# A change to a kernel

A Trainium2 kernel in raw Bass. Each change is traced through the code before it is run; then its result is given, and at the end why.

## The inputs

From the reference program:

~~~python
D_MODEL = 1024
BATCH = 1
SEQ = 256
DEPTH = 2
N_MIXERS = 4
D_FF = 2816
EPS = 1e-6
S5_GROUP = 16
S5_GROUPS = D_MODEL // S5_GROUP
S5_STATE = 64
DT_MIN = 1e-3
DT_MAX = 1e-1
CONV_W = 31
GM_CHUNK = 128
GM_E = 2 * D_MODEL
GM_HEADS = 8
HEAD_DIM = 64
AT_HEADS = D_MODEL // HEAD_DIM
PATTERNS = ((128, 1), (512, 4), (2048, 16))
N_PATTERNS = len(PATTERNS)
BLOCK = 128
NUM_BUCKETS = 32
MAX_DISTANCE = 2048
N_A_LAYERS = DEPTH // 2
N_B_LAYERS = DEPTH - N_A_LAYERS
ALPHA = (2.0 * DEPTH) ** 0.25
BETA = (8.0 * DEPTH) ** -0.25
LN_EPS = 1e-5
NEG_INF = -1e30
RET_HEADS = 4
RET_QK_DIM = D_MODEL // RET_HEADS
RET_V_DIM = 2 * D_MODEL // RET_HEADS
RET_CHUNK = 128
RET_IN = 2 * RET_HEADS * RET_QK_DIM + 2 * RET_HEADS * RET_V_DIM
NSA_HEADS = 16
NSA_GROUPS = 4
NSA_REP = NSA_HEADS // NSA_GROUPS
NSA_HEAD_DIM = D_MODEL // NSA_HEADS
N_BRANCH = 3
CMP_STRIDE = 16
CMP_LEN = 2 * CMP_STRIDE
CMP_HIDDEN = 256
SLC_BLOCK = 64
SLC_TOPK = 16
WINDOW = 512
Q_BLOCK = 128
PEER_HEADS = 8
def setup_inputs(seed=0):
    out = dict(first_inputs(seed))
    for name, value in second_inputs(seed + 1).items():
        if name != "x":
            out[name + "_2"] = value
    return out
def setup_inputs(seed=0):
    import zlib
    import numpy as np
    out = dict(_drawn_inputs(seed))
    spreads = {}
    factors = {'s5_a_re': 200.0,
     's5_b_glu': 8.0,
     'cv_b_in': 6.198,
     'cv_dw_b': 3.854,
     'cv_ln_b': 6.541,
     'cv_b_out': 4.499,
     'ada_b_2': 3.247,
     'kv_ada_b_2': 29.218,
     'cmp_pe_2': 8.0,
     'cmp_b1_2': 64.0,
     's5_a_im': 15.884,
     's5_log_dt': 15.933,
     's5_b_re': 23.762,
     's5_b_im': 24.406,
     's5_c_re': 23.658,
     's5_c_im': 24.693}
    for name, (base, spread) in spreads.items():
        noise = np.random.default_rng([zlib.crc32(name.encode()), seed]).standard_normal(out[name].shape)
        drawn = base * np.exp(spread * noise) if base else spread * noise
        out[name] = jnp.asarray(drawn.astype(out[name].dtype))
    for name, factor in factors.items():
        out[name] = (out[name] * factor).astype(out[name].dtype)
    return out
~~~

## The kernel

This version passes the check below. Parts that the changes do not touch are left out, as marked.

~~~python
from contextlib import ExitStack, contextmanager, nullcontext
import numpy as np
import concourse.bass as bass
from concourse import mybir
ALU = mybir.AluOpType
ACT = mybir.ActivationFunctionType
AX = mybir.AxisListType
F32 = mybir.dt.float32
F32R = mybir.dt.float32r
U32 = mybir.dt.uint32
I32 = mybir.dt.int32
P = 128
D = 1024
KC = D // P
T = 256
TT = T // P
FF = 2816
TILE = 1024
RING = 4
HALVES = 8
AHEAD = 2
# ... lines 22 to 32 left out
PH, PK, PTOP = 8, 128, 16
ON_VECTOR, ON_GPSIMD, ON_SCALAR = (0, 1), (2,), (3,)
HELD = 40
# ... lines 36 to 45 left out
STATE, GH = 64, 16
ST = D // GH * STATE // P
# ... lines 48 to 68 left out
class Ring:
    def __init__(self, k, total):
        self.k, self.total = k, total
        self.landed = [k.nc.alloc_semaphore(f"landed{j}") for j in range(RING)]
        self.hi_done = k.nc.alloc_semaphore("hi_done")
        self.lo_done = k.nc.alloc_semaphore("lo_done")
        self.used = k.nc.alloc_semaphore("used")
        self.early = k.nc.alloc_semaphore("early")
        self.issued = self.next = self.n_early = self.split_to = 0
    def take(self, n):
        first = self.next
# ... lines 80 to 89 left out
    def split_hi(self, act, n, i=0, halves=(0, 1)):
        act.wait_ge(self.landed[n % RING], 16 * (n // RING + 1) + 16 * i)
        for half in halves:
            if not known(i) or n >= HALVES // 2:
                act.wait_ge(self.used, 2 * n + half - HALVES + 1 + 2 * RING * i)
            act.activation(self.part(n, half, 0), self.raw(n, half), ACT.Copy).then_inc(self.hi_done, 1)
# ... lines 96 to 106 left out
    def stream(self, sp, early=(), late=(), before_late=None):
# ... lines 108 to 112 left out
        def load(n, i=0):
            if not known(i) or n >= RING:
                sp.wait_ge(self.lo_done, 2 * (n - RING) + 2 + 2 * RING * i)
            sp.dma_start(self.k.ring[:, n % RING, :], self.k.dram["wts"][n + i * RING]).then_inc(self.landed[n % RING], 16)
# ... lines 117 to 132 left out
            n += 1
        self.issued = end
        if early or late:
            sp.wait_ge(self.early, self.n_early)
# ... lines 137 to 152 stand in the diff
            nc.gpsimd.sem_clear(range(numbers[begin], numbers[at - 1] + 1))
# ... lines 154 to 160 stand in the diff
    def done(self, ins):
        ins.then_inc(self.sem, 1)
        self.n += 1
# ... lines 164 to 178 left out
        first = full * unroll
    else:
        first = unroll
    for f in range(first, n):
        body(f, f % unroll, f // unroll)
def col(k, name, i):
    at = COLS[name]
    return k.cols[:, at + i:at + i + 1] if known(i) else k.cols[:, bass.ds(i + at, 1)]
def bc(ap, shape):
    return ap.broadcast_to(shape)
def rows_to_columns(k, src):
    with stage(k, "turned hi") as (s, block):
        @block.sync
        def _(sp):
            k.w.stream(sp)
        @block.tensor
        def _(pe):
            for c2 in range(KC // 2):
                for c in (2 * c2, 2 * c2 + 1):
                    for tt in range(TT):
                        at = (c % 2) * T + tt * P
                        last = pe.transpose(k.ps[:, 4 + c2, at:at + P], src[:, tt, c * P:(c + 1) * P], k.ident[:, :])
                last.then_inc(s["turned"], 1)
        two = lambda ap: ap.rearrange("p (c t) -> p c t", c=2)
        @block.scalar
        def _(act):
            for c2 in range(KC // 2):
                act.wait_ge(s["turned"], c2 + 1)
                act.activation(k.hT[:, 0, 2 * c2:2 * c2 + 2, :], two(k.ps[:, 4 + c2, :]), ACT.Copy).then_inc(s["hi"], 1)
        @block.vector
        def _(v):
            for c2 in range(KC // 2):
                v.wait_ge(s["hi"], c2 + 1)
                v.tensor_tensor(k.hT[:, 1, 2 * c2:2 * c2 + 2, :], two(k.ps[:, 4 + c2, :]),
                                k.hT[:, 0, 2 * c2:2 * c2 + 2, :].bitcast(F32), ALU.subtract)
# ... lines 214 to 217 left out
        def _(sp):
            k.w.stream(sp)
        @block.scalar
        def _(act):
            for h in range(2):
                c = slice(h * n // 2, (h + 1) * n // 2)
                act.activation(dst[0][:, c], src[:, c], ACT.Copy).then_inc(s["hi"], 1)
        @block.vector
        def _(v):
            for h in range(2):
                c = slice(h * n // 2, (h + 1) * n // 2)
                v.wait_ge(s["hi"], h + 1)
                v.tensor_tensor(dst[1][:, c], src[:, c], dst[0][:, c].bitcast(F32), ALU.subtract)
# ... lines 231 to 236 left out
class LastNorm:
    def __init__(self, k, gate, ln_g, ln_b, out):
        self.k, self.gate, self.ln_g, self.ln_b, self.out = k, gate, ln_g, ln_b, out
    def leave(self, s, block, last):
# ... lines 241 to 248 left out
        def _(sp):
            sp.dma_start(k.row[:, 0, :], k.dram["rows"][ROWS[ln_g]]).then_inc(s["g_in"], 16)
            sp.dma_start(k.row[:, 1, :], k.dram["rows"][ROWS[ln_b]]).then_inc(s["b_in"], 16)
            for n, (tt, cols) in enumerate(pieces):
                sp.wait_ge(s["l_normed"], n + 1)
                sp.dma_start(rows[:, tt, cols], k.x[:, tt, cols]).then_inc(s["out_done"], 16)
            sp.wait_ge(s["out_done"], 16 * len(pieces))
        @block.scalar
        def _(act):
            for tt in range(TT):
                act.wait_ge(s["l_moments"], tt + 1)
                act.activation(root(tt), aggr(tt)[:, 1:2], ACT.Sqrt, bias=k.eps[:, 2:3]).then_inc(s["l_rooted"], 1)
# ... lines 261 to 304 left out
class Leaving:
    def __init__(self, k, s, last):
        self.k, self.s, self.last = k, s, last
# ... lines 308 to 317 left out
class PostNorm:
    def __init__(self, k, s, leaving, coef, biased=False):
        self.k, self.s, self.leaving, self.coef, self.biased = k, s, leaving, coef, biased
# ... lines 321 to 359 left out
        for cols in halves:
# ... lines 361 to 363 left out
class Entry:
    sems = "e_biased e_gained e_squared e_rooted e_updated e_normed e_turned e_hi e_lo e_dve"
    def __init__(self, k, pre, post=False, coef=1.0, bias=False):
        self.k, self.pre, self.post, self.coef, self.bias, self.more = k, pre, post, coef, bias, None
        self.left = self.splits_first = False
    bank = (0, 1, 2, 2, 3, 3, 7, 7)
# ... lines 370 to 376 left out
        at = norm.at
# ... lines 378 to 407 left out
        def _(pe):
            leaving.warm(pe, LEAVE_WARM)
    def enter_left(self, s, block, first, done):
        k, pre = self.k, self.pre
        root, inv = k.stat[:, 15:16], k.stat[:, 17:18]
        @block.scalar
        def _(act):
            for kc in range(KC):
                act.wait_ge(s["e_turned"], self.banks(kc))
                act.activation(k.hT[:, 0, kc, :], self.turned(kc), ACT.Copy, scale=col(k, "norm_pre", pre * KC + kc)).then_inc(s["e_hi"], 1)
        @block.vector
        def _(v):
            st = Steps(v, s["e_dve"])
            st.link(v.reciprocal(inv, root))
            for cols in IN_HALVES:
                v.tensor_scalar(k.tmp[:, 1, cols], k.x[:, 1, cols], inv, None, ALU.mult).then_inc(s["e_normed"], 1)
            for kc in range(KC):
                v.wait_ge(s["e_hi"], self.of_bank(kc))
                v.scalar_tensor_tensor(k.hT[:, 1, kc, :], self.turned(kc), col(k, "norm_pre", pre * KC + kc),
                                       k.hT[:, 0, kc, :].bitcast(F32), ALU.mult, ALU.subtract).then_inc(s["e_lo"], 1)
        @block.tensor
        def _(pe):
            for kc in range(KC):
                pe.transpose(self.turned(kc)[:, 0:P], k.tmp[:, 0, kc * P:(kc + 1) * P], k.ident[:, :])
            for kc in range(KC):
                pe.wait_ge(s["e_normed"], 1 + kc // (KC // 2))
                last = pe.transpose(self.turned(kc)[:, P:T], k.tmp[:, 1, kc * P:(kc + 1) * P], k.ident[:, :])
                if self.of_bank(kc) == kc + 1:
                    last.then_inc(s["e_turned"], 1)
# ... lines 437 to 440 left out
    def enter(self, s, block, first, done):
# ... lines 442 to 444 left out
        k, post, pre = self.k, self.post, self.pre
# ... lines 446 to 450 left out
        bank = (0, 1, 2, 2, 3, 3, 7, 7)
        turned = lambda kc: k.ps[:, bank[kc], (kc % 2) * T:(kc % 2) * T + T]
# ... lines 453 to 455 left out
        def _(act):
# ... lines 457 to 476 left out
            for kc in range(KC):
                act.wait_ge(s["e_turned"], banks(kc))
                act.activation(k.hT[:, 0, kc, :], turned(kc), ACT.Copy, scale=col(k, "norm_pre", pre * KC + kc)).then_inc(s["e_hi"], 1)
        @block.vector
        def _(v):
# ... lines 482 to 513 left out
            for kc in range(KC):
                v.wait_ge(s["e_hi"], of_bank(kc))
                v.scalar_tensor_tensor(k.hT[:, 1, kc, :], turned(kc), col(k, "norm_pre", pre * KC + kc),
                                       k.hT[:, 0, kc, :].bitcast(F32), ALU.mult, ALU.subtract).then_inc(s["e_lo"], 1)
        @block.tensor
        def _(pe):
            warm(k, pe, first, WARM if post else 0)
            for tt in range(TT):
                pe.wait_ge(s["e_normed"], tt + 1)
                for kc in range(KC):
                    last = pe.transpose(turned(kc)[:, tt * P:(tt + 1) * P], k.tmp[:, tt, kc * P:(kc + 1) * P], k.ident[:, :])
# ... lines 525 to 533 stand in the diff
        junk = k.ps[:, 4:6, :].rearrange("p b n -> p (b n)")
# ... lines 535 to 550 stand in the diff
            for tt in range(TT):
                v.wait_ge(s["e_rooted"], tt + 1)
                st.link(v.reciprocal(inv(tt), root(tt)))
                v.tensor_scalar(k.tmp[:, tt, :], k.x[:, tt, :], inv(tt), None, ALU.mult).then_inc(s["e_normed"], 1)
            k.w.split_lo(v, first)
            for kc in range(KC):
# ... lines 557 to 564 stand in the diff
                    last = pe.transpose(self.turned(kc)[:, tt * P:(tt + 1) * P], k.tmp[:, tt, kc * P:(kc + 1) * P], k.ident[:, :])
                    if tt == TT - 1 and self.of_bank(kc) == kc + 1:
                        last.then_inc(s["e_turned"], 1)
def ln_row(k, n):
    return k.big[:, 28672 + 1024 * n:29696 + 1024 * n]
def ln_loads(k, gate, which=None):
    loads = [(ln_row(k, 0), bc(k.mod_rows[gate:gate + 1, :], [P, D]))]
    if which:
        loads += [(ln_row(k, 1), k.dram["rows"][ROWS["ln_g" + which]]), (ln_row(k, 2), k.dram["rows"][ROWS["ln_b" + which]])]
    return loads
class ModEntry:
    sems = "e_gained e_squared e_rooted e_updated e_inverse e_normed e_turned e_value e_odd e_hi e_lo e_dve e_rows"
    def __init__(self, k, norm, ln=True, coef=1.0, more=None):
        self.k, self.norm, self.ln, self.coef, self.more = k, norm, ln, coef, more
        self.left = False
    def leave(self, s, block, last, stored=None):
# ... lines 581 to 631 left out
        def _(pe):
            leaving.warm(pe, LEAVE_WARM)
            if self.ln:
                pe.wait_ge(s["l_normed"], 1)
                for kc in range(KC):
                    pe.transpose(self.turned(kc)[:, 0:P], k.x[:, 0, kc * P:(kc + 1) * P], k.ident[:, :])
    def turned(self, kc):
        at = kc // 2 % 2 * T
# ... lines 640 to 642 left out
    def enter(self, s, block, first, done):
# ... lines 644 to 687 left out
        def _(v):
# ... lines 689 to 732 left out
            for kc in range(KC):
# ... lines 734 to 738 left out
                v.tensor_tensor(k.hT[:, 1, kc, :], self.value(kc), k.hT[:, 0, kc, :].bitcast(F32), ALU.subtract).then_inc(s["e_lo"], 1)
# ... lines 740 to 770 left out
class SplitEntry:
    sems = "e_sum e_func e_hi e_lo"
# ... lines 773 to 775 left out
    def __init__(self, k, src, other=None, cleared=()):
        self.k, self.src, self.other, self.more, self.cleared = k, src, other, None, cleared
    def enter(self, s, block, first, done):
        k, src, other = self.k, self.src, self.other
        @block.gpsimd
        def _(pool):
            for tile in self.cleared:
                pool.memset(tile, 0.0)
# ... lines 784 to 797 left out
        def _(v):
# ... lines 799 to 803 left out
            for kc in range(KC):
# ... lines 805 to 807 left out
                v.tensor_tensor(k.hT[:, 1, kc, :], src[:, kc, :], k.hT[:, 0, kc, :].bitcast(F32), ALU.subtract).then_inc(s["e_lo"], 1)
GIVEN = 2
class GivenEntry(SplitEntry):
# ... lines 811 to 813 left out
    def enter(self, s, block, first, done):
        k, src = self.k, self.src
        @block.scalar
        def _(act):
            for kc in range(GIVEN, KC):
                act.activation(k.hT[:, 0, kc, :], src[:, kc, :], ACT.Copy).then_inc(s["e_hi"], 1)
        @block.vector
        def _(v):
            for kc in range(GIVEN, KC):
                v.wait_ge(s["e_hi"], kc + 1 - GIVEN)
                v.tensor_tensor(k.hT[:, 1, kc, :], src[:, kc, :], k.hT[:, 0, kc, :].bitcast(F32), ALU.subtract).then_inc(s["e_lo"], 1)
# ... lines 825 to 828 left out
def splitting(k, block, first, n, after=None, act_first=None, entry=None, ahead=0, beside=None, leave=None, root=True):
# ... lines 830 to 876 left out
def entering_products(k, pe, n, high, low, s):
# ... lines 878 to 891 left out
    for t in range(2):
        for kc in range(KC):
            pe.wait_ge(s["e_lo"], kc + 1)
# ... lines 895 to 923 left out
        for tt in range(TT):
# ... lines 925 to 927 left out
    for tt in range(TT):
        for at, (n, lhsT, gated) in enumerate(tiles):
# ... lines 930 to 941 left out
    def part(at, tt, half, used=False):
# ... lines 943 to 959 left out
def project_columns(k, n, evacuate, early=(), entry=None, ahead=0, finish=None, root=True):
    first = k.w.take(n)
    with stage(k, "stored " + (entry.sems if entry else "")) as (s, block):
# ... lines 963 to 965 left out
        def _(sp):
            k.w.stream(sp, early)
# ... lines 968 to 990 left out
        beside = finished if finish else (lambda v, f: entry.rows(v, s, f)) if isinstance(entry, ModEntry) else None
        splitting(k, block, first, n, after, entry=entry, ahead=ahead, beside=beside, root=root)
def project_rows(k, groups=1, evacuate=None, start=True, stop=True, ahead=0, late=(), entry=None, beside=None, leave=None, behind=None):
    n = KC * groups
    first = k.w.take(n)
    part = entry.part if entry else lambda kc, lo: k.hT[:, lo, kc, :]
    names = "stored beside " + (entry.sems if entry else "") + (LEAVE_SEMS if leave else "") + (behind.sems if behind else "")
    with stage(k, names) as (s, block):
# ... lines 999 to 1001 left out
        def _(sp):
            k.w.stream(sp, (), late)
        @block.tensor
        def _(pe):
            for f in range(n - 2 if leave else n):
# ... lines 1007 to 1009 left out
                if entry and f >= entry.given:
                    pe.wait_ge(s["e_lo"], f + 1 - entry.given)
# ... lines 1012 to 1029 left out
        splitting(k, block, first, n, after if evacuate else None, ahead=ahead, entry=entry,
                  beside=beside and (lambda v, f: beside(v, s["beside"], f)), leave=leave, root=not behind)
# ... lines 1032 to 1035 left out
class ModAccumulation:
    sems = "mod_bias mod_used mod_landed0 mod_landed1 mod_landed2 mod_landed3"
    def __init__(self, k, first_row, rows, at):
        self.k, self.row, self.rows, self.n = k, first_row, rows, KC * rows
        self.acc = [k.big[:, at + D * r:at + D * r + D] for r in range(rows)]
        self.issued = self.summed = 0
    def tile(self, m):
        at = MOD_AT + D * (m % MOD_BUFS)
        return self.k.big[:, at:at + D]
    def load(self, act, s):
# ... lines 1046 to 1049 left out
        if m % KC == 0:
            act.dma_start(self.acc[m // KC], self.k.dram["mod_bias"][self.row + m // KC]).then_inc(s["mod_bias"], 16)
        if m >= MOD_BUFS:
            act.wait_ge(s["mod_used"], m - MOD_BUFS + 1)
        act.dma_start(self.tile(m), self.k.dram["mod_wts"][self.row * KC + m]).then_inc(s[f"mod_landed{m % MOD_BUFS}"], 16)
# ... lines 1055 to 1082 left out
class ModSums:
    def __init__(self, k, parts, kept, bank, norms, s):
        self.k, self.kept, self.bank, self.norms, self.s = k, kept, bank, norms, s
        self.rows = [(p.row + r, p.acc[r]) for p in parts for r in range(p.rows)]
        self.gates = [(n, row) for n, (row, acc) in enumerate(self.rows) if row in GATES]
        self.first = self.rows[0][0]
# ... lines 1089 to 1120 left out
    def columns(self, act):
        k, n_rows = self.k, len(self.rows)
        act.wait_ge(self.s["m_turned"], 1)
        turned = k.ps[:, self.bank:self.bank + 2, :].rearrange("p b n -> p (b n)").rearrange("p (c g n) -> p n g c", c=KC, g=MOD_GROUPS)
        cols = k.mod_cols[:, KC * self.first:KC * (self.first + n_rows)].rearrange("p (n c) -> p n c", c=KC)
# ... lines 1126 to 1147 left out
class HeldUps:
    def __init__(self, k, n, func, dst, bank, s):
        self.k, self.n, self.func, self.dst, self.bank, self.s = k, n, func, dst, bank, s
        self.first = k.w.take(n)
# ... lines 1152 to 1170 left out
def held_downs(k, items, src, s, block, lo_in_order, summed, ready, gelus, weights):
    first = k.w.take(items)
    k.w.split_to = first + items + AHEAD
    @block.sync
    def _(sp):
        k.w.stream(sp)
    @block.tensor
    def _(pe):
        def item(f, j, i):
            if known(f) and f == 0:
                summed(pe)
            pe.wait_ge(s["held"], f + 1)
            row_product(k, pe, first + j, lambda tt, half: k.ps[:, 2 * tt + half, :],
                        lambda lo, tt: k.gatedT[:, j % 2, lo, tt * P:(tt + 1) * P], known(f) and f == 0, False, i)
        rounds(pe, items, RING, item)
    @block.scalar
    def _(act):
        def item(f, j, i):
            if known(f):
                gelus(act, f)
            k.w.split_hi(act, first + j + AHEAD, i)
        rounds(act, items, RING, item)
    @block.vector
    def _(v):
        def item(f, j, i):
            k.w.split_lo(v, first + j + AHEAD, i)
            if known(f):
                weights(v, f)
        lo_in_order(v)
        rounds(v, items, RING, item)
    @block.gpsimd
    def _(pool):
        def item(f, j):
# ... lines 1204 to 1207 left out
            pool.tensor_tensor(k.gatedT[:, j % 2, 0, :], a, bc(k.iota[:, 0:1], [P, T]), ALU.subtract).then_inc(s["held_hi"], 1)
# ... lines 1209 to 1213 left out
def gated_mlp(k, items, ups, func, factor, early=(), start=True, beside=None, entry=None, ahead=0, late=(), paired=True, within=None, ready=None, leave=None):
# ... lines 1215 to 1221 left out
    first = k.w.take(n_tiles)
# ... lines 1223 to 1227 left out
    names = ["activated multiplied gated_hi gated" + (" low_out up_sum" if paired else "") + (LEAVE_SEMS + " last_hi last_lo" if leave else "")] + [x.sems for x in (beside, entry) if x]
    with (nullcontext(within) if within else stage(k, " ".join(names))) as (s, block):
# ... lines 1230 to 1234 left out
        def _(sp):
            if beside:
                beside.loads(sp, s)
            k.w.stream(sp, early, late)
# ... lines 1239 to 1241 left out
        def _(pe):
            def up(f, j, n, i):
                if not known(f) or f >= deep:
                    pe.wait_ge(s["up_sum" if paired else "multiplied"], f - deep + 1)
# ... lines 1246 to 1333 left out
        def _(act):
# ... lines 1335 to 1349 left out
            def close(f, j):
                act.wait_ge(s["up_sum"], f + 1)
                act.activation(k.acted[:, j % 2, :], k.acted[:, j % 2, :], func).then_inc(s["activated"], 1)
# ... lines 1353 to 1381 left out
        def _(pool):
            def item(f, j, i):
# ... lines 1384 to 1388 left out
                pool.tensor_tensor(k.gatedT[:, j % 2, 0, :], k.acted[:, j % 2, :], bc(k.iota[:, 0:1], [P, T]),
# ... lines 1390 to 1393 left out
                if beside and known(f):
                    beside.clear(pool, s, f)
# ... lines 1396 to 1398 left out
def ffn(k, i, j, entry, leave, early=(), beside=None, ahead=AHEAD, paired=True):
    factor = (lambda f, j: k.other[:, j % 2, :]) if paired else (lambda f, j: k.ps[:, 4 + j % 4, T:2 * T])
    gated_mlp(k, FF // P, 2, ACT.Silu, factor, early, beside=beside, entry=entry, ahead=ahead,
              late=row_loads(k, f"post{i}{2 * j}") if ahead else (), paired=paired, leave=leave)
(A_RE, A_IM, DT, S5_MAG, TH, RED, KQ, SINH, COS, SIN, AB_RE, AB_IM, NR_, DEN, T0, T1, T2, T3, F_RE, F_IM) = range(20)
POW, FKR, PWR = 20, 30, 38
def s5_par(k):
    return k.big[:, 2048:2048 + 64 * ST].rearrange("p (n s) -> p n s", s=ST)
class ScanLayout:
    def __init__(self, k):
        big = k.big
        of_tiles = lambda at: big[:, at:at + 4096].rearrange("p (s m) -> p s m", s=ST)
        self.into = [of_tiles(2048 + 4096 * n) for n in range(2)]
        self.turned = [of_tiles(10240 + 4096 * n) for n in range(2)]
        self.outof = [of_tiles(18432 + 4096 * n) for n in range(2)]
        self.cos, self.sin = (big[:, 26624 + 2048 * n:28672 + 2048 * n].rearrange("p (s q) -> p s q", s=ST) for n in range(2))
        self.cx = [big[:, 30720 + 1024 * n:31744 + 1024 * n].rearrange("p (s h) -> p s h", s=ST) for n in range(2)]
# ... lines 1416 to 1418 left out
        self.chunks = k.tmp[:, :, :].rearrange("p a n -> p (a n)").rearrange("p (s q) -> p s q", s=ST)
        self.mag4 = k.gain[:, :, :, :].rearrange("p a b c -> p (a b c)")[:, 0:ST]
        picks = k.pickT[:, :, :].rearrange("p a n -> p (a n)")
        acted = k.acted[:, :, :].rearrange("p b t -> p (b t)")
        self.skip = [acted, picks[:, 0:512]]
        self.mult = picks[:, 512:768]
        self.work = [big[:, 2048 + 512 * g:2560 + 512 * g] for g in range(8)]
# ... lines 1426 to 1434 stand in the diff
        self.sums = [[big[:, 8192 + 1024 * b + 512 * n:8704 + 1024 * b + 512 * n].rearrange("p (s h) -> p s h", s=ST) for n in range(2)]
                     for b in range(2)]
        self.prod = big[:, 6144:7168].rearrange("p (s q) -> p s q", s=ST)
        blocks_of = lambda dst, slot: [(dst, slot + GH * h, h) for h in range(2)]
        self.places = ([blocks_of(self.at.turned, 32 * (STEP - 1 - n)) for n in range(STEP)] +
                       [blocks_of(self.at.outof, 32 * n) for n in range(STEP)])
        self.pieces = None
    def loads(self, sp, s):
        for m, dst in enumerate(self.bc_in):
            sp.dma_start(dst, self.k.dram["s5_bc"][m]).then_inc(s["bc_in"], 16)
    def clear(self, pool, s, f):
        for m, at, begin, end in ((0, 0, 16, 28), (1, 0, 28, 32), (1, 1, 0, 8), (2, 1, 8, 20), (3, 1, 20, 32)):
            if m == f:
                pool.memset(self.at.outof[at][:, begin:end, :], 0.0).then_inc(s["zeroed"], 1)
    BEGIN = 2
    def scalar(self, act, n, s):
# ... lines 1451 to 1456 stand in the diff
                if n == self.FIRST + self.PACE * b + 5 + part:
                    self.place(act, s, b, part)
        if n == 3:
# ... lines 1460 to 1465 stand in the diff
                act.activation(self.at.cx[1][ps, :, cs], self.bc_in[3][ps], ACT.Copy, scale=-1.0)
        if n == 1:
            act.wait_ge(s["red"], 1)
            act.activation(par[:, S5_MAG, :], par[:, S5_MAG, :], ACT.Exp).then_inc(s["mag_exp"], 1)
        elif n == 2:
            act.wait_ge(s["red"], 2)
            act.activation(par[:, SIN, :], par[:, RED, :], ACT.Sin).then_inc(s["sines"], 1)
            act.activation(par[:, SINH, :], par[:, RED, :], ACT.Sin, scale=0.5).then_inc(s["sines"], 1)
# ... lines 1474 to 1479 left out
        for dst, at, h in self.places[b]:
# ... lines 1481 to 1491 left out
    def work(self, v, s):
        k, par, at = self.k, self.par, self.at
        st = Steps(v, s["table"])
        q = lambda n: par[:, n, :]
        tt = lambda o, a, b, op: st.link(v.tensor_tensor(q(o), q(a), q(b), op))
# ... lines 1497 to 1614 left out
def s5(k, entry, leave):
    at = ScanLayout(k)
    into, turned, outof, inner, chunks = at.into, at.turned, at.outof, at.inner, at.chunks
    cols_of = lambda name, n: k.cols[:, COLS[name]:COLS[name] + n]
    first = k.w.take(KC)
# ... lines 1620 to 1630 left out
    with stage(k, "stored g_turned g_act g_dve moved " + entry.sems) as (s, block):
# ... lines 1632 to 1634 left out
        def _(sp):
            k.w.stream(sp)
# ... lines 1637 to 1660 left out
        splitting(k, block, first, KC, after, entry=entry, ahead=AHEAD)
# ... lines 1662 to 1665 left out
        def _(act):
            act.wait_ge(s["stored"], KC)
            for n in range(0, 16, 2):
                act.wait_ge(s["g_turned"], n + 1)
                act.activation(*put(n), ACT.Copy).then_inc(s["g_act"], 1)
                act.activation(*moves(KC - 2)[n], ACT.Copy)
        @block.vector
        def _(v):
            v.wait_ge(s["stored"], KC)
            for n in range(1, 16, 2):
                v.wait_ge(s["g_turned"], n + 1)
                v.tensor_copy(*put(n)).then_inc(s["g_dve"], 1)
                v.tensor_copy(*moves(KC - 2)[n])
# ... lines 1679 to 1692 left out
    with stage(k, "v_ready v_read dve mult_ready zed by_sin s_real s_ready m_ready m_zeroed m_stored y_ready y_read y_hi") as (s, block):
        @block.sync
        def _(sp):
            k.w.stream(sp)
        @block.tensor
        def _(pe):
# ... lines 1699 to 1709 left out
            def outputs(g):
# ... lines 1711 to 1716 left out
                for r in range(STEP):
                    cols = slice(32 * r, 32 * r + 32)
# ... lines 1719 to 1828 left out
    first = k.w.take(KC)
# ... lines 1830 to 1832 left out
        def _(sp):
            k.w.stream(sp)
        @block.tensor
        def _(pe):
            for f in range(KC):
                if f >= 4:
                    pe.wait_ge(s["stored"], f - 3)
                column_product(k, pe, first + f, k.ps[:, 4 + f % 4, 0:T])
# ... lines 1841 to 1894 left out
    first = k.w.take(n_tiles)
# ... lines 1896 to 1903 left out
        def _(sp):
            def gated(sp):
                sp.wait_ge(s["gated_v"], len(CONV_VECTOR))
                sp.wait_ge(s["gated_p"], len(CONV_GPSIMD + CONV_TENSOR))
            k.w.stream(sp, (), row_loads(k, "post11", "cv_b_out"), gated)
            mod.stored(sp)
# ... lines 1910 to 2114 left out
def retention(k, mods, entry, leave):
# ... lines 2116 to 2126 left out
    def store(act, g, tt, h, ps):
        cols = slice((g % 2) * 1024 + h * 512, (g % 2) * 1024 + h * 512 + 512)
# ... lines 2129 to 2149 left out
class RetentionScores:
    sems = " scored decayed"
    def __init__(self, k, qk, dec, prob, heads, evacuated=0):
        self.k, self.qk, self.dec, self.prob, self.heads, self.evacuated = k, qk, dec, prob, heads, evacuated
# ... lines 2154 to 2172 left out
        def _(v):
            for n in range(len(self.heads)):
                self.decay(v, s, n)
def retention_core(k, mods, qk, val, gate, dec, prob, leave):
# ... lines 2177 to 2180 left out
    first = k.w.take(n_tiles)
# ... lines 2182 to 2187 left out
    bank = lambda h, tt: 4 + 2 * (h % 2) + tt
# ... lines 2189 to 2192 left out
    with stage(k, names + LEAVE_SEMS) as (s, block):
# ... lines 2194 to 2196 left out
        def _(sp):
            k.w.stream(sp, (), ln_loads(k, 2, "00"))
            mod.stored(sp)
        @block.tensor
        def _(pe):
            def attend(h):
# ... lines 2203 to 2205 left out
                cols = slice(512 * h, 512 * h + 512)
# ... lines 2207 to 2284 left out
        def _(pool):
            mod.gpsimd(pool)
            for f in range(AHEAD, n_tiles + AHEAD):
                k.w.split_lo(pool, first + f)
# ... lines 2289 to 2328 left out
def peer(k, layer, entry, late, ahead, leave):
# ... lines 2330 to 2349 left out
    W = big.rearrange("p (i t) -> p i t", i=PK)
# ... lines 2351 to 2355 left out
    iota = k.ps[:, 7, 0:P]
    with stage(k, PEER_SEMS) as (s, block):
        beside = HeldUps(k, HELD, func, W[:, PK - HELD:, :], 6, s)
        extra = k.w.take(EXTRA)
        @block.sync
        def _(sp):
            k.w.stream(sp)
        @block.gpsimd
        def _(pool):
            beside.lo_parts(pool, AHEAD, HELD + AHEAD)
# ... lines 2366 to 2605 left out
def shared_kv(k, entry):
# ... lines 2607 to 2623 left out
    first = k.w.take(4)
    with stage(k, "blocked") as (s, block):
        @block.sync
        def _(sp):
            k.w.stream(sp)
# ... lines 2629 to 2646 left out
        def beside(v, f):
            for m in range(6 * f - 6, 6 * f) if 1 <= f <= 2 else range(12, 16) if f == 3 else ():
                blocked(v, 1, m)
        splitting(k, block, first, 4, after, ahead=AHEAD, beside=beside, root=False)
        @block.gpsimd
        def _(pool):
            for m in range(16):
                blocked(pool, 0, m)
    first = k.w.take(8)
    k.w.split_to = first + 8 + AHEAD
    blocks = lambda lo, c: part(k, lo, 32, NB)[:, 16 * c:16 * c + 16, :]
    NB = NG * NCMP
    with stage(k, "blocks_hi blocks_lo w2_in rows turned gelued spread zeroed multiplied") as (s, block):
        @block.sync
        def _(sp):
            sp.dma_start(w2k, k.dram["cmp_w2k"]).then_inc(s["w2_in"], 16)
            sp.dma_start(w2v, k.dram["cmp_w2v"]).then_inc(s["w2_in"], 16)
            k.w.stream(sp)
# ... lines 2665 to 2694 left out
        def _(act):
            for c in range(2):
                act.activation(blocks(0, c), blk[:, c], ACT.Copy).then_inc(s["blocks_hi"], 1)
# ... lines 2698 to 2715 left out
        def _(v):
            for c in range(2):
                v.wait_ge(s["blocks_hi"], c + 1)
                v.tensor_tensor(blocks(1, c), blk[:, c], blocks(0, c).bitcast(F32), ALU.subtract).then_inc(s["blocks_lo"], 1)
# ... lines 2720 to 2737 left out
def nsa(k, leave):
# ... lines 2739 to 2782 left out
    with stage(k, names) as (s, block):
        @block.sync
        def _(sp):
            k.w.stream(sp)
        @block.tensor
        def _(pe):
# ... lines 2789 to 2837 left out
            def values(p):
# ... lines 2839 to 2960 left out
        def _(pool):
# ... lines 2962 to 2967 left out
            def early(fours):
# ... lines 2969 to 2971 left out
                pool.tensor_tensor(hi, src, bc(k.iota[:, 0:1].unsqueeze(2), [P, 4, P]), ALU.subtract).then_inc(s["early_hi"], 1)
# ... lines 2973 to 3042 left out
def build(nc, dram, out, total):
    with ExitStack() as ctx:
        def sb(name, shape, dt=F32):
# ... lines 3046 to 3052 stand in the diff
        k.parts = sb("parts", [P, HALVES, 2, HALF], F32R)
        k.tmp = sb("tmp", [P, TT, D])
        k.big_t = sb("big", [P, PK * T])
        k.big = k.big_t[:, :]
        k.ident = sb("ident", [P, P])
        k.iota = sb("iota", [P, P])
# ... lines 3059 to 3062 left out
        k.cols = sb("cols", [P, NCOLS])
# ... lines 3064 to 3069 left out
        k.ps = ctx.enter_context(nc.psum_tensor("ps", [P, 8, 512], F32))
        k.row = k.big[:, 24576:26624].rearrange("p (a n) -> p a n", a=2)
        k.w = Ring(k, total)
        k.mod_rows = nc.dram_tensor("mod_rows", (14, D), F32).ap()
        k.kT = k.big[:, 16384:17408].rearrange("p (c t) -> p c t", c=4)
# ... lines 3075 to 3081 stand in the diff
                for n in (A_RE, A_IM, DT):
# ... lines 3083 to 3118 stand in the diff
            lambda: peer(k, 0, to_peer0, ln_loads(k, 5, "01"), AHEAD, to_kv),
            lambda: (shared_kv(k, to_kv), nsa(k, to_peer1)),
            lambda: peer(k, 1, to_peer1, ln_loads(k, 13), 0, LastNorm(k, ln_row(k, 0), "ln_g11", "ln_b11", out)),
        ]
# ... lines 3123 to 3135 left out
def lay_out(a):
# ... lines 3137 to 3156 left out
    both = column_tiles(a["cv_w_in"][0])
# ... lines 3158 to 3179 left out
    def cols(vec):
# ... lines 3181 to 3194 left out
    s5_par = np.stack([states(a["s5_a_re"]), states(a["s5_a_im"]), states(np.repeat(a["s5_log_dt"].reshape(-1), STATE))])
# ... lines 3196 to 3218 left out
        "x_in": a["x"].reshape(T, D), "wts": np.stack(tiles), "mod_wts": mod_tiles, "cols_in": np.concatenate(parts, axis=1),
# ... lines 3220 to 3225 left out
def program(nc, mybir, arrays):
    dram = {n: nc.dram_tensor(n, v.shape, mybir.dt.from_np(v.dtype), kind="ExternalInput").ap() for n, v in arrays.items()}
# ... lines 3228 to 3238 left out
~~~

## The check

Each version is built for the chip and then run in the instruction-level simulator with its race detector on. The run must end, and the outputs must be finite and agree with the reference within bounds. A version can fail by a data race, a semaphore race, a deadlock, NaN or inf, wrong values, a read of memory that it has not written, or a refusal by the build. The simulator fills memory that was never written with NaN and refuses most reads of bytes that still belong to an earlier tile.

## Change 1, to the kernel above

~~~diff
--- before.py
+++ after.py
@@ -137,16 +137,23 @@
     def split_before(self, first):
         return max(0, self.split_to - first)
 @contextmanager
-def stage(k, names):
+def stage(k, names, on=False):
     nc = k.nc
     k.stages += 1
     sems = {n: nc.alloc_semaphore(f"{n}_{k.stages}") for n in names.split()}
-    with nc.Block(no_gpsimd_drain=True) as block:
-        yield sems, block
-        @block.gpsimd
-        def _(pool):
-            pool.drain()
-    numbers = sorted(x.num for x in sems.values())
+    k.opened += list(sems.values())
+    if k.block is None:
+        k.blocks = ExitStack()
+        k.block = k.blocks.enter_context(nc.Block(no_gpsimd_drain=True))
+    yield sems, k.block
+    if on:
+        return
+    @k.block.gpsimd
+    def _(pool):
+        pool.drain()
+    k.blocks.close()
+    k.block, sems, k.opened = None, k.opened, []
+    numbers = sorted(x.num for x in sems)
     begin = 0
     for at in range(1, len(numbers) + 1):
         if at == len(numbers) or numbers[at] != numbers[at - 1] + 1:
@@ -154,7 +161,7 @@
             begin = at
     for x in k.cleared:
         nc.release_semaphore(x)
-    k.cleared = list(sems.values())
+    k.cleared = sems
 class Steps:
     def __init__(self, eng, sem):
         self.eng, self.sem, self.n = eng, sem, 0
@@ -525,9 +532,9 @@
                     if tt == TT - 1 and of_bank(kc) == kc + 1:
                         last.then_inc(s["e_turned"], 1)
 class FirstEntry(Entry):
-    def __init__(self, k, pre):
+    def __init__(self, k, pre, landed):
         super().__init__(k, pre)
-        self.splits_first = True
+        self.splits_first, self.landed = True, landed
     def enter(self, s, block, first, done):
         k, pre = self.k, self.pre
         mean, root, inv = (lambda tt, at=at: k.stat[:, at + tt:at + tt + 1] for at in (2, 6, 10))
@@ -535,16 +542,17 @@
         @block.scalar
         def _(act):
             for tt in range(TT):
+                act.wait_ge(self.landed[f"x{tt}_in"], 16)
                 act.activation(junk, k.x[:, tt, :], ACT.Square, scale=1.0 / 32, accum_out=mean(tt)).then_inc(s["e_squared"], 1)
                 act.wait_ge(s["e_squared"], tt + 1)
                 act.activation(root(tt), mean(tt), ACT.Sqrt, bias=k.eps[:, 0:1]).then_inc(s["e_rooted"], 1)
             k.w.split_hi(act, first)
-            k.w.split_hi(act, first + 1, halves=(0,))
+            act.wait_ge(self.landed["cols_in"], 16)
             for kc in range(KC):
                 act.wait_ge(s["e_turned"], self.banks(kc))
                 act.activation(k.hT[:, 0, kc, :], self.turned(kc), ACT.Copy, scale=col(k, "norm_pre", pre * KC + kc)).then_inc(s["e_hi"], 1)
                 if kc == KC - 1:
-                    k.w.split_hi(act, first + 1, halves=(1,))
+                    k.w.split_hi(act, first + 1)
         @block.vector
         def _(v):
             st = Steps(v, s["e_dve"])
@@ -557,8 +565,17 @@
                 v.wait_ge(s["e_hi"], self.of_bank(kc))
                 v.scalar_tensor_tensor(k.hT[:, 1, kc, :], self.turned(kc), col(k, "norm_pre", pre * KC + kc),
                                        k.hT[:, 0, kc, :].bitcast(F32), ALU.mult, ALU.subtract).then_inc(s["e_lo"], 1)
+        @block.gpsimd
+        def _(pool):
+            at = ScanLayout(k)
+            pool.wait_ge(s["e_lo"], KC)
+            for m in (at.turned[0][:, ST // 2:ST], at.turned[1]):
+                pool.memset(m, 0.0)
+            pool.memset(at.outof[0][:, 0:ST // 2, :], 0.0).then_inc(self.landed["cleared"], 1)
+            pool.wait_ge(self.landed["iota_in"], 16)
         @block.tensor
         def _(pe):
+            pe.wait_ge(self.landed["ident_in"], 16)
             for tt in range(TT):
                 pe.wait_ge(s["e_normed"], tt + 1)
                 for kc in range(KC):
@@ -1426,9 +1443,9 @@
         self.z = [big[:, 6144 + 512 * g:6656 + 512 * g] for g in range(8)]
 class ScanTables:
     sems = "bc_in dt_exp mag_exp red sines zeroed table summed placed"
-    def __init__(self, k):
+    def __init__(self, k, landed):
         big = k.big
-        self.k, self.par, self.at = k, s5_par(k), ScanLayout(k)
+        self.k, self.par, self.at, self.landed = k, s5_par(k), ScanLayout(k), landed
         self.bc_in = [big[:, 4096 + 512 * n:4608 + 512 * n].rearrange("p (s h) -> p s h", s=ST) for n in range(4)]
         self.terms = [big[:, 6144 + 1024 * n:7168 + 1024 * n].rearrange("p (n s h) -> p n s h", n=2, s=ST) for n in range(2)]
         self.pairs = [big[:, 4096 + 1024 * n:5120 + 1024 * n].rearrange("p (n s h) -> p n s h", n=2, s=ST) for n in range(2)]
@@ -1451,6 +1468,7 @@
         par = self.par
         n -= self.BEGIN
         if n == 0:
+            act.wait_ge(self.landed["par_in"], 48)
             act.activation(par[:, DT, :], par[:, DT, :], ACT.Exp).then_inc(s["dt_exp"], 1)
         for b in range(2 * STEP):
             for part in range(2):
@@ -1460,6 +1478,7 @@
             k = self.k
             act.activation(k.c_act[:, :], k.cols[:, COLS["c"]:COLS["c"] + KC], ACT.Silu)
             act.wait_ge(s["bc_in"], 64)
+            act.wait_ge(self.landed["cleared"], 1)
             for h in range(2):
                 ps, cs = slice(64 * h, 64 * h + 64), slice(GH * h, GH * h + GH)
                 act.activation(self.at.cx[0][ps, :, cs], self.bc_in[2][ps], ACT.Copy)
@@ -3046,7 +3065,7 @@
             return ctx.enter_context(nc.sbuf_tensor(name, shape, dt))
         k = Kernel()
         k.nc, k.stages, k.dram = nc, 0, dram
-        k.cleared = []
+        k.cleared, k.opened, k.block = [], [], None
         k.ring = sb("ring", [P, RING, TILE])
         k.x = sb("x", [P, TT, D])
         k.hT = sb("hT", [P, 2, KC, T], F32R)
@@ -3075,7 +3094,8 @@
         k.val = k.big[:, 15360:16384].rearrange("p (c n) -> p c n", c=TT)
         k.kcT = k.big[:, 15104:15164]
         k.vc = k.big[:, 14848:15104]
-        with stage(k, "in_ par_in eps_in") as (s, block):
+        with stage(k, "x0_in x1_in cols_in ident_in iota_in par_in eps_in cleared", on=True) as (landed, block):
+            s = landed
             @block.scalar
             def _(act):
                 par = s5_par(k)
@@ -3083,36 +3103,33 @@
                     act.dma_start(par[:, n, :], dram["s5_par"][n]).then_inc(s["par_in"], 16)
                 act.wait_ge(s["eps_in"], 1)
                 load_root_table(k, act)
-                act.wait_ge(s["par_in"], 48)
             @block.vector
             def _(v):
                 v.memset(k.eps[:, 0:1], EPS).then_inc(s["eps_in"], 1)
                 v.memset(k.select[:, 0:MOD_ROWS - 1], 0.0)
                 v.memset(k.select[:, MOD_ROWS - 1:MOD_ROWS], 1.0)
                 v.memset(k.select[:, MOD_ROWS:], 0.0)
-                for m in (*ScanLayout(k).cx, ScanLayout(k).turned[0]):
-                    v.memset(m, 0.0)
                 v.memset(k.eps[:, 1:2], 4 * EPS)
                 v.memset(k.eps[:, 2:3], LN_EPS)
             @block.gpsimd
             def _(pool):
-                pool.memset(ScanLayout(k).turned[1], 0.0)
-                pool.memset(ScanLayout(k).outof[0][:, 0:ST // 2, :], 0.0)
+                for m in (*ScanLayout(k).cx, ScanLayout(k).turned[0][:, 0:ST // 2]):
+                    pool.memset(m, 0.0)
             @block.sync
             def _(sp):
-                sp.dma_start(k.x[:, :, :], k.dram["x_in"].rearrange("(a p) n -> p a n", p=P)).then_inc(s["in_"], 16)
-                sp.dma_start(k.cols[:, :], k.dram["cols_in"]).then_inc(s["in_"], 16)
-                sp.dma_start(k.ident[:, :], k.dram["ident_in"]).then_inc(s["in_"], 16)
-                sp.dma_start(k.iota[:, :], k.dram["iota_in"]).then_inc(s["in_"], 16)
+                for tt in range(TT):
+                    sp.dma_start(k.x[:, tt, :], k.dram["x_in"][tt * P:(tt + 1) * P]).then_inc(s[f"x{tt}_in"], 16)
+                sp.dma_start(k.ident[:, :], k.dram["ident_in"]).then_inc(s["ident_in"], 16)
+                sp.dma_start(k.cols[:, :], k.dram["cols_in"]).then_inc(s["cols_in"], 16)
                 k.w.stream(sp)
-                sp.wait_ge(s["in_"], 64)
+                sp.dma_start(k.iota[:, :], k.dram["iota_in"]).then_inc(s["iota_in"], 16)
         mods = [ModAccumulation(k, *rows) for rows in (MOD_FFN01, MOD_FFN10, MOD_FFN11)]
         to_s5, to_ffn01, to_ffn10, to_conv = Entry(k, 1, True, 0.5), Entry(k, 2, True), Entry(k, 3, True, 0.5), Entry(k, 4, True, 0.5)
         to_ffn11, to_ret = Entry(k, 5, True, bias=True), ModEntry(k, N_RET, ln=False, coef=0.5)
         to_peer0 = ModEntry(k, N_PEER0)
         to_kv, to_peer1 = ModEntry(k, N_KV, more=(N_NSA, other_columns(k))), ModEntry(k, N_PEER1)
         steps = [
-            lambda: ffn(k, 0, 0, FirstEntry(k, 0), to_s5, beside=ScanTables(k), paired=False), lambda: s5(k, to_s5, to_ffn01),
+            lambda: ffn(k, 0, 0, FirstEntry(k, 0, landed), to_s5, beside=ScanTables(k, landed), paired=False), lambda: s5(k, to_s5, to_ffn01),
             lambda: ffn(k, 0, 1, to_ffn01, to_ffn10, beside=mods[0]),
             lambda: ffn(k, 1, 0, to_ffn10, to_conv, beside=mods[1]), lambda: conv(k, mods[:2], to_conv, to_ffn11),
             lambda: ffn(k, 1, 1, to_ffn11, to_ret, beside=mods[2]), lambda: retention(k, mods[2:], to_ret, to_peer0),
~~~

### Trace

1. The hunks, in order.
 - `stage` gains `on`; `k.opened`, `k.block` and `k.blocks` keep one Block and a list of semaphores open over two stages.
 - `k.cleared = sems` is now a list.
 - `FirstEntry` takes `landed`. Scalar waits on `x{tt}_in` and `cols_in`, and both halves of tile `first + 1` split after the last `e_hi`. A gpsimd body clears `turned[0][:, 16:32]`, `turned[1]` and `outof[0][:, 0:16]`, increments `cleared` and waits for `iota_in`. PE waits for `ident_in`.
 - `ScanTables` takes `landed`; scalar waits for `par_in` 48 and `cleared` 1.
 - `build`: the first stage stays open, `x` comes in two DMAs, the `in_` and `par_in` waits go, and the `cx` and `turned[0][:, 0:16]` memsets move to gpsimd.

2. Lifetime of the block. The first stage finds `k.block` None, opens a Block, yields and returns at `if on: return`. The ffn stage finds `k.block` set, adds its semaphores to `k.opened` and yields the same block. On exit it drains pool, closes the stack, and rebinds `k.block, sems, k.opened = None, k.opened, []`. The right side is evaluated first, so `sems` is the full list. The `landed` dict is a separate object and survives. `x.num for x in sems` iterates semaphores, as does the later `for x in k.cleared`. Each semaphore is in the list once, and its clear comes after the block, beyond every wait on it. A third stage opens a fresh Block.

3. Number of semaphores. The first stage had 3 and now has 8, cleared with the ffn's set. The stage after holds 8 more unreleased ones at most; later, larger stages such as peer do not see them. Whether the total reaches the limit cannot be formed, but the growth is confined to the early stages.

4. Order of the bodies on one engine. Does the new gpsimd body come before the pool items that read `k.iota`? In `gated_mlp` the scalar activations and PE up products need the `hT` that `enter` makes. `enter` must therefore be registered before the bodies at `def _(pe)` and `def _(act)`, and the pool item body stands after both. `enter` registers all its engines in one call. The iota wait precedes `pool.tensor_tensor(... bc(k.iota[:, 0:1] ...))`.

5. `x`. SP issues `k.x[:, tt, :]` from `x_in[tt * P:(tt + 1) * P]`, [128, 1024] on both sides, the same mapping as `(a p) n -> p a n`. Scalar waits `x0_in` 16, squares, then `x1_in` 16. Vector reads `k.x[:, tt, :]` after `e_rooted` tt+1, which follows that wait. Each semaphore has one DMA, so 16 is the full count. The leaving code comes after these in the chain.

6. `cols`. Scalar waits `cols_in` before its first `col(...)`. Vector's `col` read follows `e_hi` from that scalar activation. `k.c_act` is read from `cols` on scalar later in the same queue. `ident`: PE waits before its first transpose, and all later PE transposes follow in its queue.

7. `eps` and `select`. Column 0 is guarded by `eps_in` 1, on scalar, before the `Sqrt`. Column 1 (`4 * EPS`) would need an order too if the leaving code of this ffn, which now shares the block, read it. What would order it? Vector's memset precedes its `tensor_scalar` with `e_normed`; PE waits for that, then increments `e_turned`; scalar waits for `e_turned`. The Trainium skill, in its TensorE page, says ScalarE and VectorE are strict FIFO, and the DVE page adds that the next op does not start until the pipe empties. It warns that adjacent DVE ops may still read stale data; here a semaphore wait and several vector ops, including the linked reciprocal, lie between. `select` is not read by the printed code of this ffn.

8. `par`. Three DMAs on scalar's queue share `par_in`; 48 is the total of all three, so no partial mixture meets it. Scalar waits at n = 0 before reading `DT`. Vector's `work` reads `A_RE` and `A_IM` too, and its start is left out. `dt_exp` is incremented after the wait, so a vector wait on it before the first read would cover all three. That line is not visible.

9. Clears, by address in `big` (ST = 32). `turned[0]` is 10240..14336: the first half 10240..12288 is cleared early, the second after `e_lo`. `turned[1]` is 14336..18432, `outof[0][:, 0:16]` is 18432..20480, `cx` is 30720..32768. Parameters are 2048..4096 and `bc_in` 4096..6144, so the incoming DMAs touch no cleared bytes. The union of clears equals the old one.

10. Who writes the cleared tiles afterwards? Scalar fills `cx` at n = 3 after `cleared` 1. Are the earlier `cx` memsets, which carry no increment, covered? They precede in the pool queue; the GPSIMD page says a core starts the next instruction only after its own share, and completion needs all eight cores. So the last memset's completion implies the earlier ones. That page's warning is about cores reading other cores' partitions; no pool instruction here reads them. Placements on scalar happen at `FIRST + PACE * b + 5 + part`; with a non-negative `FIRST` that is n ≥ 5, after the n = 3 wait. `FIRST` and the body of `place` are left out. `clear` at f = 0 touches `outof[0][:, 16:28]`, disjoint from 0:16.

11. Does any wait form a cycle? Pool waits `e_lo` 8, made by vector from `e_hi` 8, made by scalar from `e_turned`, made by PE from `e_normed`. None needs pool. Scalar's n = 3 wait needs pool only after those. Pool's `iota_in` needs SP to finish the first `k.w.stream(sp)`. Formerly that call sat in a stage that had to close before any split, so it cannot depend on `lo_done` from the ffn.

12. Moved split. `hi_done` rises by 2 for `first` before the `e_hi` loop, enough for vector's `split_lo(v, first)`. Tile 1 now adds 2 after kc = 7, in the same order of halves. Since n = 1 < 4, there is no `used` wait. Tile 1's low part must come after `e_normed` or on another engine; vector's printed code here needs only tile 0. No cycle.

13. Other readers of `iota`. Pool is covered. If vector's scan work reads `iota`, the order could come through a pool increment; those lines are left out. PE and scalar show no read of it in this ffn.

14. Weighing. No printed line gives a fault. The riskiest accesses are vector's first reads of `par`, whose guard would be `dt_exp`, and the writes into `turned` and `cx`, closed on scalar by `act.wait_ge(self.landed["cleared"], 1)`. A data race in the hidden scan work is the leading alternative; the forecast is a pass.

Verdict before the run: it passes the check (chance of passing: 80 in 100).

### Result

The version passed the check. It also gave the right result on a Trainium2 chip.

## Why change 1 passed

A near version failed with a data race:

~~~text
PsumBankConflict: PSUM bank conflict (core 0): PE WRITE(ps) and the earlier Activation READ(ps) both use PSUM bank 0, partitions 0-31, and nothing orders them: the earlier instruction is Activation instruction #627 and engine PE is only synchronized with Activation instructions through #624.
Prior Instruction I-6489 : ACT Activation wait:S[rows_in_7]>=1 out=[dt.float32@ps_set+2048:[[4096, 128], [1, 512]], dt.float32@stat_set:[[42, 128], [1, 1]]] in=[dt.float32@ps_set:[[4096, 128], [1, 512]], 0, 0.03125, 0] func=ActivationFunctionType.Square  update:S[l_squared_7]++1
[cut]
~~~

From that version to this one (the hunks that bear on the fault; 10 others are left out):

~~~diff
--- before.py
+++ after.py
@@ -147,5 +147,5 @@
         k.block = k.blocks.enter_context(nc.Block(no_gpsimd_drain=True))
     yield sems, k.block
-    if on or k.stages in (7,):
+    if on:
         return
     @k.block.gpsimd
~~~

The easiest place to break was the block boundary. Every printed `with stage(...)` except the first is called without `on`, so `if on: return` is skipped and `k.blocks.close()` ends the shared block.

The near version had `if on or k.stages in (7,)`, so stage 7 stayed open. Its message reports a PE write to PSUM bank 0, partitions 0-31, against an earlier Activation `Square` that reads bank 0 and increments `l_squared_7`. PE was synchronized with Activation only through #624, and the read is #627. The PE instruction is not named; it is likely one of the next stage's. The close of the block had ordered the two. The deciding rule comes from the message; the PSUM page agrees that two engines on one bank and quadrant at once collide.

The one boundary that is removed has no printed PE work before it. The waits on `x{tt}_in`, `cols_in`, `ident_in`, `iota_in`, `par_in` and `cleared` take over what the block's end ordered. Inside `FirstEntry` the `junk` output uses banks 4-5, while the transposes use 0-3 and 7. The body of `load_root_table` is left out.

The trace in hindsight. Step 2 decided the boundary: one stage pair is merged and a third stage opens a fresh Block. Steps 5, 6, 10 and 11 closed the replaced waits.

The trace never asked which PSUM banks could meet across a merged boundary, which is the near version's fault.

Step 4 inferred the order of registration from left-out lines. Steps 8 and 13 rested on left-out vector scan work, and step 10 on the unseen `FIRST` and `place`. The pass settles that the simulator met no fault from these, and that the semaphore total in step 3 fits; it does not show the left-out lines themselves. Step 7 quotes the DVE pipe rule without the page's remark that a next op that is not held starts earlier; its `e_normed` chain does not depend on that rule alone.

To carry over. When a change merges two blocks, list for each engine what the removed boundary ordered, PSUM banks between PE and Activation included, and find the wait that now orders each pair.
